# A change to a kernel

A Trainium2 kernel in raw Bass. Each change is traced through the code before it is run; then its result is given, and at the end why.

## The inputs

From the reference program:

~~~python
D_MODEL = 1024
BATCH = 1
SEQ = 256
DEPTH = 2
HEAD_DIM = 64
N_HEADS_A = D_MODEL // (2 * HEAD_DIM)
N_HEADS_B = D_MODEL // (2 * HEAD_DIM)
N_HEADS_C = D_MODEL // (2 * HEAD_DIM)
A_WIDTH = N_HEADS_A * HEAD_DIM
B_WIDTH = N_HEADS_B * HEAD_DIM
HYB_IN = 3 * A_WIDTH + 3 * B_WIDTH + N_HEADS_B
DIFF_QK = 2 * N_HEADS_C * HEAD_DIM
DIFF_V = N_HEADS_C * 2 * HEAD_DIM
D_FF = 2816
CONV_WIDTH = 3
ROPE_THETA = 10000.0
DILATED_PATTERNS = ((128, 1), (512, 4), (2048, 16))
BLOCK_Q = 128
NORM_EPS = 1e-6
SUBLN_EPS = 1e-5
N_EVEN = (DEPTH + 1) // 2
N_ODD = DEPTH // 2
CHUNK = 64
Q_BLOCK = 128
EPS = 1e-6
A_HEADS = 8
A_NOPE = 64
A_ROPE = 32
A_VDIM = 64
A_QLORA = 256
A_KVLORA = 128
B_HEADS = 4
B_DIM = 64
POOL_WINDOWS = (2, 4, 8, 16)
POOL_CH = 64
A_WIDTH_2 = A_HEADS * A_VDIM
B_WIDTH_2 = B_HEADS * B_DIM
C_WIDTH = len(POOL_WINDOWS) * POOL_CH
D_MIX = A_WIDTH_2 + B_WIDTH_2 + C_WIDTH
A_IN = A_QLORA + A_KVLORA + A_ROPE
B_IN = 3 * B_WIDTH_2
D_IN = A_IN + B_IN + C_WIDTH
def setup_inputs(seed=0):
    out = dict(first_inputs(seed))
    for name, value in second_inputs(seed + 1).items():
        if name != "x":
            out[name + "_2"] = value
    return out
def setup_inputs(seed=0):
    import zlib
    import numpy as np
    out = dict(_drawn_inputs(seed))
    spreads = {}
    factors = {'q_norm_g_2': 5.3,
     'kv_norm_g_2': 3.049,
     'final_g_2': 21.821,
     'pool_scale_2': 2.824,
     'b_group_2': 15.222}
    for name, (base, spread) in spreads.items():
        noise = np.random.default_rng([zlib.crc32(name.encode()), seed]).standard_normal(out[name].shape)
        drawn = base * np.exp(spread * noise) if base else spread * noise
        out[name] = __import__('jax').numpy.asarray(drawn.astype(out[name].dtype))
    for name, factor in factors.items():
        out[name] = (out[name] * factor).astype(out[name].dtype)
    return out
~~~

## The kernel

This version passes the check below. Parts that the changes do not touch are left out, as marked.

~~~python
import math
import numpy as np
import concourse.bass as bass
from concourse import mybir
from contextlib import ExitStack
F32 = mybir.dt.float32
F32R = mybir.dt.float32r
ALU = mybir.AluOpType
ACT = mybir.ActivationFunctionType
AX = mybir.AxisListType
P = 128
S = 256
NT = S // P
D = 1024
KT = D // P
HD = 64
DFF = 2816
FT = DFF // P
NFB = FT // 2
NE = 32
NG = 4
EG = NE // NG
DE = 256
LAYERS = 2
CH = 2048
RING = 3
AHEAD = 2
NEG = -1e30
# ... lines 29 to 37 left out
C_FFN = [C_HYB_OUT + 4, 0]
# ... lines 39 to 41 left out
C_LAYER = [C_FFN[1] + 3 * NFB, 0]
C_IN2, C_UQ, C_UKV, C_OUT2, C_ROUTER, C_MOE = 0, 6, 7, 8, 12, 13
C_PER_LAYER = C_MOE + 3 * NE
C_LAYER[1] = C_LAYER[0] + C_PER_LAYER
NCHUNK = C_LAYER[1] + C_PER_LAYER
def _columns(fields):
    at, out = 0, {}
    for name, n in fields:
        out[name] = (at, at + n)
        at += n
    return out, at
SMALL, SMALL_N = _columns([
    ("attn_g", 2 * KT), ("ffn_g", 2 * KT), ("norm1_g", 2 * KT), ("norm2_g", 2 * KT), ("c_g", 2 * 3),
    ("subln", 1), ("conv_b", 2 * FT), ("conv_w", 2 * 3 * FT), ("b_f", 1), ("router_b", 2 * (NG + NE)),
    ("pool_scale", 2 * 256), ("lam", 4 * HD), ("pool_w", 2 * 2 * HD)])
CONST, CONST_N = _columns([
# ... lines 58 to 64 stand in the diff
def t_layer(l, j):
    return 6 + 4 * l + j
def build(nc, x, stream, small, const, fgain, out):
    es = ExitStack()
    with es:
        def sb(name, shape, dt=F32):
            return es.enter_context(nc.sbuf_tensor(name, shape, dt))
        def sem(name):
            return es.enter_context(nc.semaphore(name))
        raw = sb("raw", [P, RING, CH])
        wh = sb("w_high", [P, RING, CH], F32R)
        wl = sb("w_low", [P, RING, CH], F32R)
        h = sb("residual", [P, NT, D])
        tok = sb("tok", [P, NT, D])
        xh = sb("x_high", [P, KT, S], F32R)
        xl = sb("x_low", [P, KT, S], F32R)
        ch = sb("c_high", [P, 3, S], F32R)
        cl = sb("c_low", [P, 3, S], F32R)
        qT = sb("qT", [P, 8, S])
        kT = sb("kT", [P, 8, S])
# ... lines 85 to 99 left out
        conv, gate = rope_a[:, :, 0:S], rope_a[:, :, S:2 * S]
        hid, dT = rope_b[:, :, 0:S], rope_b[:, :, S:2 * S]
        gh = sb("hid_high", [P, 2, 2, S], F32R)
        gl = sb("hid_low", [P, 2, 2, S], F32R)
# ... lines 104 to 118 left out
        f_w = [s[:, i * S:(i + 1) * S] for s, i in ((spare_c, 1), (spare_c, 2), (spare_s, 0), (spare_s, 1),
                                                    (spare_c, 0), (spare_s, 2))]
        spare_q = qk_tok[:, :, :].rearrange("p t d -> p (t d)")
# ... lines 122 to 128 stand in the diff
        chunk_in = [sem(f"chunk_in{i}") for i in range(RING)]
        w_high, w_low, chunk_used = map(sem, ("w_high_ready", "w_low_ready", "chunk_used"))
        ssq_ready, rstd_ready, tok_ready = map(sem, ("ssq_ready", "rstd_ready", "tok_ready"))
        pool_step = sem("pool_step")
        t_done, t_high, t_low = map(sem, ("t_done", "t_high_ready", "t_low_ready"))
        h_ready = sem("h_ready")
        dve_step, act_step = sem("dve_step"), sem("act_step")
        qk_tok_ready, qk_tr, qkT_ready, v_ready = map(sem, ("qk_tok_ready", "qk_transposed", "qkT_ready", "v_ready"))
        rope_ready = sem("rope_ready")
        f_done, f_tok_ready, f_trans, f_z, f_neg, f_ln, negc_ready = map(sem, (
            "forget_done", "forget_tok_ready", "forget_transposed", "forget_z_ready", "forget_neg_ready",
            "forget_ln_ready", "neg_c_ready"))
        s_done, nm_ready, p_ready, p_tr, pT_ready, pv_done, o_done = map(sem, (
            "scores_done", "neg_max_ready", "probs_ready", "probs_transposed", "probsT_ready", "pv_done", "o_done"))
        hss_ready, hrs_ready, lam_sum, lam_exp = map(sem, ("head_ssq_ready", "head_rstd_ready", "lam_sum", "lam_exp"))
        conv_init, conv_ready, silu_ready, hid_ready, g_high, g_low = map(sem, (
            "conv_init", "conv_ready", "silu_ready", "hid_ready", "hid_high_ready", "hid_low_ready"))
# ... lines 146 to 151 stand in the diff
            "stick_z_done", "stick_na_ready", "stick_ln_ready", "stick_sp_ready", "stick_cum_done",
            "stick_d_ready", "stick_a_ready", "stick_pv_done", "stick_o_done"))
        pool_d, pool_dT, pool_y = map(sem, ("pool_d_done", "pool_dT_ready", "pool_y_done"))
        r_done, r_sub, r_exp, r_dif, r_exp2, comb_ready = map(sem, (
            "router_done", "router_sub_ready", "router_exp_ready", "router_dif_ready", "router_exp2_ready", "combine_ready"))
        block = es.enter_context(nc.Block())
        def cs(name, a=0, b=None):
            lo, hi = CONST[name]
            return con[:, lo + a:hi if b is None else lo + b]
        def ps(name, a=0, b=None):
            lo, hi = SMALL[name]
            return sml[:, lo + a:hi if b is None else lo + b]
        ident = cs("ident")
        @block.sync
        def _(sync):
# ... lines 167 to 169 left out
            for c in range(RING):
                sync.dma_start(raw[:, c, :], stream[c]).then_inc(chunk_in[c], 16)
            sync.dma_start(fg[:, :], fgain[0]).then_inc(fg_in, 16)
            def load(c, u):
                sync.wait_ge(w_low, c - RING + 1)
# ... lines 175 to 183 left out
        def _(pool):
            step = [0]
            def link(ins):
                step[0] += 1
                ins.then_inc(pool_step, 1)
                pool.wait_ge(pool_step, step[0])
            def power(dst, src, n, scale, eps, ready):
                link(nc.gpsimd.tensor_scalar(msq[:, 0:n], src, scale, eps, ALU.mult, ALU.add))
                nc.gpsimd.tensor_tensor(dst, msq[:, 0:n], cs("minus_half", 0, n), ALU.pow).then_inc(ready, 1)
# ... lines 193 to 205 left out
            for l in range(LAYERS):
                rms()
                pool.wait_ge(c_ssq_ready, l + 1)
                link(nc.gpsimd.tensor_tensor(msq[:, 0:4], cssq[:, :], cs("inv_c"), ALU.mult))
# ... lines 210 to 215 stand in the diff
            step = [0]
            norm = [0]
            def link(ins):
                step[0] += 1
                ins.then_inc(act_step, 1)
                act.wait_ge(act_step, step[0])
            def split(c, off=0):
                if isinstance(off, int) and c + RING * off >= NCHUNK:
                    return
                u = c % RING
                act.wait_ge(chunk_in[u], (off + c // RING) * 16 + 16)
                if c >= RING or not isinstance(off, int):
                    act.wait_ge(chunk_used, off * RING + (c - RING + 1))
                nc.scalar.activation(wh[:, u, :], raw[:, u, :], ACT.Copy).then_inc(w_high, 1)
            def rms(residual):
                for t in range(NT):
                    if residual:
                        act.wait_ge(h_ready, 2 * (residual - 1) + t + 1)
# ... lines 234 to 238 left out
            def high(q, dst, gain, free):
                act.wait_ge(chunk_used, free) if free else None
                nk = dst.shape[1]
                for b in range(T_BANKS[q]):
                    act.wait_ge(t_done, T_BASE[q] + b + 1)
                    for k in range(2 * b, min(2 * b + 2, nk)):
                        ins = nc.scalar.activation(dst[:, k, :], B[4 + b][:, (k % 2) * S:(k % 2) * S + S], ACT.Copy,
                                                   scale=gain(k))
# ... lines 247 to 255 left out
            def copy_v(c, banks, at, src=None):
                act.wait_ge(chunk_used, c + 1)
                for t in range(NT):
                    nc.scalar.activation(v[:, t, at:at + 512], B[banks + t][:, :], ACT.Copy).then_inc(v_ready, 1)
# ... lines 260 to 279 left out
            def plain(c0, n):
                for c in range(c0, c0 + n):
                    split(c + AHEAD)
            def glu(l):
                c0 = C_FFN[l]
                nc_b, nc_w = SMALL["conv_b"][0] + l * FT, SMALL["conv_w"][0] + l * 3 * FT
                def tile(f, fi, u, c, off, lookahead):
                    act.wait_ge(chunk_used, off * RING + (c + 1))
                    if not isinstance(f, int) or f >= 2 or l:
                        act.wait_ge(hid_ready, fi - 1)
                    wcol = sml[:, bass.ds(f + (nc_w + 2 * FT), 1)]
                    bcol = sml[:, bass.ds(f + nc_b, 1)]
                    nc.scalar.activation(conv[:, u, :], B[4 + u][:, 0:S], ACT.Identity, bias=bcol,
                                         scale=wcol).then_inc(conv_init, 1)
                    if lookahead is not None:
                        split(lookahead, off)
                    act.wait_ge(conv_ready, fi * 2 + 2)
                    nc.scalar.activation(gate[:, u, :], conv[:, u, :], ACT.Silu).then_inc(silu_ready, 1)
                def high_part(fi, u, buf, free):
                    act.wait_ge(hid_ready, fi + 1)
                    if free is not None:
                        act.wait_ge(chunk_used, free)
                    nc.scalar.activation(gh[:, buf, u, :], hid[:, u, :], ACT.Copy).then_inc(g_high, 1)
# ... lines 303 to 308 left out
                with act.Fori(0, (NFB - 1) // 2) as i:
                    for j in range(2):
                        c = c0 + 2 + 3 * j
                        for u in range(2):
                            fi = i * 4 + (f0 + 2 + 2 * j + u)
                            f = i * 4 + (2 + 2 * j + u)
                            if u == 0:
                                split(c + AHEAD, i * 2)
                            tile(f, fi, u, c + u, i * 2, c + 1 + AHEAD if u == 0 else None)
                            high_part(fi, u, (1 + j) % 2, i * 6 + (c - 3))
                        split(c + 2 + AHEAD, i * 2)
# ... lines 320 to 349 stand in the diff
            act.wait_ge(const_in, 16)
            act.wait_ge(small_in, 16)
            high(T_L0, xh, lambda k: ps("attn_g", k, k + 1), 0)
            split(AHEAD)
# ... lines 354 to 378 left out
            for l in range(LAYERS):
# ... lines 380 to 383 left out
                act.wait_ge(chunk_used, c0 + 2)
# ... lines 385 to 431 left out
                high(t_layer(l, 3), xh, lambda k: ps("norm2_g", l * KT + k, l * KT + k + 1), c0 + C_ROUTER)
# ... lines 433 to 440 left out
        def _(dve):
            step = [0]
            tt, ts, stt = nc.vector.tensor_tensor, nc.vector.tensor_scalar, nc.vector.scalar_tensor_tensor
            def link(ins):
                step[0] += 1
                ins.then_inc(dve_step, 1)
                dve.wait_ge(dve_step, step[0])
            def split(c, off=0):
                if isinstance(off, int) and c + RING * off >= NCHUNK:
                    return
                u = c % RING
                dve.wait_ge(w_high, off * RING + (c + 1))
                tt(wl[:, u, :], raw[:, u, :], wh[:, u, :].bitcast(F32), ALU.subtract).then_inc(w_low, 1)
            def plain(c0, n):
                for c in range(c0, c0 + n):
                    split(c + AHEAD)
# ... lines 457 to 491 left out
            def attention(first, n, masks, scale, dv, diff, last):
# ... lines 493 to 506 left out
                def outputs(a):
# ... lines 508 to 511 left out
                    for t in range(NT):
                        z = B[4 + a % 2][:, t * dv:(t + 1) * dv]
                        col = (a // 2 if diff else a) * dv
# ... lines 515 to 530 left out
            def residual(c_of_half):
                for half in range(2):
                    dve.wait_ge(chunk_used, c_of_half[half] + 1)
                    for t in range(NT):
                        cols = slice(half * 512, half * 512 + 512)
                        ins = tt(h[:, t, cols], h[:, t, cols], B[2 * half + t][:, :], ALU.add)
                        if half:
                            ins.then_inc(h_ready, 1)
            def glu(l):
                c0 = C_FFN[l]
                cw = SMALL["conv_w"][0] + l * 3 * FT
                def tile(f, fi, u, buf):
# ... lines 543 to 551 left out
                    tt(hid[:, u, :], gate[:, u, :], B[4 + u][:, S:2 * S], ALU.mult).then_inc(hid_ready, 1)
                    dve.wait_ge(g_high, fi + 1)
                    tt(gl[:, buf, u, :], hid[:, u, :], gh[:, buf, u, :].bitcast(F32), ALU.subtract).then_inc(g_low, 1)
# ... lines 555 to 568 left out
                residual([c0 + 3 * NFB - 1] * 2)
            def route(l):
                A3 = lambda j, n: rw[:, j, 0:NT * n].rearrange("p (t e) -> p t e", t=NT)
                col = lambda j: rw[:, j, 0:NT]
                wide = lambda j, n: col(j).unsqueeze(2).broadcast_to([P, NT, n])
                io = lambda name, n: cs(name, 0, n).unsqueeze(1).broadcast_to([P, NT, n])
                def one_hot(src, best, eq, at, dst, n):
# ... lines 576 to 582 stand in the diff
                    ins = tt(rl[:, t, :], B[7][:, t * n:(t + 1) * n], ps("router_b", l * n, l * n + n), ALU.add)
# ... lines 584 to 601 stand in the diff
                dve.wait_ge(r_exp2, l + 1)
                link(ts(col(19), col(13), 1.0, None, ALU.add))
                link(nc.vector.reciprocal(col(19), col(19)))
                link(tt(col(20), col(19), col(18), ALU.mult))
# ... lines 606 to 641 stand in the diff
                for t in range(NT):
                    stt(h[:, t, :], h[:, t, :], rstd[:, t:t + 1], fg[:, :], ALU.mult, ALU.mult).then_inc(h_ready, 1)
            nc.vector.memset(zero[:, :].bitcast(F32), 0.0).then_inc(zero_ready, 1)
            split(0)
            split(1)
# ... lines 647 to 649 left out
            for j in range(2):
                lo = SMALL["lam"][0] + 2 * j * HD
                link(nc.vector.tensor_tensor_reduce(lamw[:, :], sml[:, lo:lo + HD], sml[:, lo + HD:lo + 2 * HD], 1.0, 0.0,
                                                    ALU.mult, ALU.add, lamb[:, j:j + 1]))
            ts(gain_sub[:, :], ps("subln"), 1.0 - LAM_INIT, None, ALU.mult).then_inc(lam_sum, 1)
# ... lines 655 to 660 left out
            stt(f_w[1], f_w[0], -1.0, f_w[0], ALU.mult, ALU.min).then_inc(f_neg, 1)
# ... lines 662 to 683 left out
            nc.vector.engine_nop().then_inc(tok_ready, 2)
# ... lines 685 to 778 left out
                low(t_layer(l, 3), xl, xh, lambda k: ps("norm2_g", l * KT + k, l * KT + k + 1))
# ... lines 780 to 784 left out
        def _(pe):
            mm = nc.tensor.matmul
            def product(o, ah, al, bh, bl, start, stop, **kw):
                mm(o, ah, bh, start=start, stop=False, **kw)
                mm(o, ah, bl, start=False, stop=False, **kw)
                return mm(o, al, bh, start=False, stop=stop, **kw)
# ... lines 791 to 846 left out
                def turn(a):
                    pe.wait_ge(p_ready, first + a + 1)
                    if a >= 2:
                        pe.wait_ge(pT_ready, first + a - 1)
                    for j in range(3):
                        ins = nc.tensor.transpose(B[2 + a % 2][:, j * P:(j + 1) * P], pr[:, a % 2, j * P:(j + 1) * P], ident)
                    ins.then_inc(p_tr, 1)
# ... lines 854 to 874 left out
            def clear():
                for i in range(4):
                    mm(B[i][:, :], zero[:, 0:P], zero[:, :], start=True, stop=False, skip_group_check=True)
            def down(c, off, buf, last):
                u = c % RING
                pe.wait_ge(w_low, off * RING + (c + 1))
                for half in range(2):
                    for t in range(NT):
                        for k in range(2):
                            lo = k * D + half * 512
                            ins = product(B[2 * half + t][:, :], gh[:, buf, k, t * P:(t + 1) * P],
                                          gl[:, buf, k, t * P:(t + 1) * P], wh[:, u, lo:lo + 512], wl[:, u, lo:lo + 512],
                                          False, last and k == 1, skip_group_check=True)
                ins.then_inc(chunk_used, 1)
            def glu(l):
                c0 = C_FFN[l]
                f0 = l * FT
                def up(fi, u, c, off):
                    if u is not None and (not isinstance(off, int) or c >= c0 + 2):
                        pe.wait_ge(hid_ready, fi - 1)
                    s = c % RING
                    pe.wait_ge(w_low, off * RING + (c + 1))
                    for g in range(2):
                        for k in range(KT):
                            lo = k * 2 * P + g * P
                            ins = product(B[4 + u][:, g * S:(g + 1) * S], wh[:, s, lo:lo + P], wl[:, s, lo:lo + P],
                                          xh[:, k, :], xl[:, k, :], k == 0, k == KT - 1)
                    ins.then_inc(chunk_used, 1)
# ... lines 903 to 905 left out
                with pe.Fori(0, (NFB - 1) // 2) as i:
                    for j in range(2):
                        c = c0 + 2 + 3 * j
                        for u in range(2):
                            up(i * 4 + (f0 + 2 + 2 * j + u), u, c + u, i * 2)
                        pe.wait_ge(g_low, i * 4 + (f0 + 2 * j + 2))
                        down(c + 2, i * 2, j, False)
                pe.wait_ge(g_low, f0 + FT)
# ... lines 914 to 954 stand in the diff
            def tokens_ready():
                toks[0] += 2
                return toks[0]
            transposes(T_L0, tok, tokens_ready())
            ready(T_L0)
            run(group(C_FB, 1, [B[5][:, 0:8], B[5][:, 8:16]], 8, kt=KT))
            mm(B[5][:, 16:24], zero[:, 0:P], zero[:, 0:8], start=True, stop=True).then_inc(f_done, 1)
# ... lines 962 to 994 left out
            for l in range(LAYERS):
# ... lines 996 to 1012 left out
                for g in range(2):
                    for t in range(NT):
                        for k in range(2):
                            lo = k * 768 + g * 384
# ... lines 1017 to 1066 left out
                for g in range(4):
                    r = slice((g % 2) * HD, (g % 2 + 1) * HD)
                    lo = SMALL["pool_w"][0] + l * 2 * HD + (g // 2) * HD
                    for t in range(NT):
                        at = t * P + (g // 2) * HD
# ... lines 1072 to 1090 left out
def _constants():
    f = np.float32
    con = np.zeros((P, CONST_N), f)
    def put(name, a):
        lo, hi = CONST[name]
        con[0:a.shape[0], lo:hi] = a.reshape(a.shape[0], hi - lo)
# ... lines 1097 to 1126 left out
    for w in (2, 4, 8, 16):
        m = np.where((lag >= 0) & (lag < w), 1.0 / np.minimum(t + 1, w), 0.0) - np.eye(S)
        m = m.T.astype(f)
        pools.append(np.concatenate([m[0:P, 0:S], m[P:S, P:S]], axis=1))
    put("pool", np.stack(pools, axis=1))
    put("sel", np.repeat(np.eye(8, dtype=f), P, axis=1))
# ... lines 1133 to 1138 stand in the diff
    out = np.zeros((NCHUNK, P, CH), np.float32)
    def tiles(w):
        return w.reshape(-1, P, w.shape[1]).transpose(1, 0, 2)
    def put(c, part):
        part = part.reshape(P, -1)
        out[c, :, 0:part.shape[1]] = part
    def columns(c, w, groups):
        for lo, hi in groups:
# ... lines 1147 to 1161 left out
    for l in range(LAYERS):
        up, down = a["ffn_w_up"][l], a["ffn_w_down"][l]
# ... lines 1164 to 1168 left out
        c0 = C_LAYER[l]
# ... lines 1170 to 1174 left out
        for e in range(NE):
            gate, up, down = (a[k][l, e // EG, e % EG] for k in ("w_gate_2", "w_up_2", "w_down_2"))
# ... lines 1177 to 1182 left out
def _small(a):
    small = np.zeros((P, SMALL_N), np.float32)
    def put(name, part):
        lo, hi = SMALL[name]
        small[0:part.shape[0], lo:hi] = part.reshape(part.shape[0], hi - lo)
# ... lines 1188 to 1220 left out
~~~

## The check

Each version is built for the chip and then run in the instruction-level simulator with its race detector on. The run must end, and the outputs must be finite and agree with the reference within bounds. A version can fail by a data race, a semaphore race, a deadlock, NaN or inf, wrong values, a read of memory that it has not written, or a refusal by the build. The simulator fills memory that was never written with NaN and refuses most reads of bytes that still belong to an earlier tile.

## Change 1, to the kernel above

~~~diff
--- before.py
+++ after.py
@@ -58,7 +58,8 @@
     ("ident", P), ("upper", P), ("ones", P), ("dilated", 384), ("causal", 384), ("chunked", 384),
     ("strict", 384), ("cos_q", NT * HD), ("sin_q", NT * HD), ("cos_k", NT * HD), ("sin_k", NT * HD),
     ("cos_m", NT * 32), ("sin_m", NT * 32), ("pool", 4 * 384), ("sel", 8 * P), ("iota", 8), ("iota64", 8),
-    ("minus_half", 16), ("inv_c", 4)])
+    ("minus_half", 16), ("inv_c", 4),
+    ("before", P), ("slot", P), ("chunk_of", 24)])
 T_BANKS = [4, 4, 4, 4, 4, 4] + [4, 2, 4, 4] * LAYERS
 T_BASE = [sum(T_BANKS[:q]) for q in range(len(T_BANKS) + 1)]
 T_L0, T_L0O, T_F0, T_L1, T_L1O, T_F1 = range(6)
@@ -122,7 +123,15 @@
         rw = spare_q[:, 0:384].rearrange("p (j n) -> p j n", j=24)
         rl = spare_q[:, 384:384 + NT * (NG + NE)].rearrange("p (t n) -> p t n", t=NT)
         rbig = spare_q[:, 512:512 + NT * NE].rearrange("p (t n) -> p t n", t=NT)
-        comb = sb("combine", [P, NT, NE])
+        comb = sb("combine", [P, NG, EG])
+        spare_v = v[:, :, :].rearrange("p t d -> p (t d)")
+        pick = spare_v[:, 0:NT * NG * P].rearrange("p (t g j) -> p t g j", t=NT, g=NG)
+        spread = spare_v[:, NT * NG * P:].rearrange("p (g t) -> p g t", g=NG)
+        ys = kT[:, 0:4, :].rearrange("p a s -> p (a s)")
+        x_over, hid_over = qT[:, 0:4, :].rearrange("p a s -> p (a s)").rearrange("p (k j) -> p k j", k=KT), qT[:, 4, :]
+        chunk_over = tok[:, :, :].rearrange("p t d -> p (t d)")
+        route_f = sb("route_values", [P, 32])
+        route_i = sb("route_integers", [P, 32], mybir.dt.int32)
         zero = sb("zero", [P, 512], F32R)
         B = [es.enter_context(nc.psum_tensor(f"bank{i}", [P, 512], F32)) for i in range(8)]
         x_in, const_in, small_in, fg_in, out_done = map(sem, ("x_in", "const_in", "small_in", "fg_in", "out_done"))
@@ -146,6 +155,13 @@
         m_silu, m_hid, m_tr, m_high, m_low = map(sem, (
             "expert_silu_ready", "expert_hid_ready", "expert_hid_transposed", "expert_high_ready", "expert_low_ready"))
         zero_ready = sem("zero_ready")
+        goh_ready, place_done, pick_ready, spread_done, spread_ready, share_ready, comb_done, route_ready = map(sem, (
+            "group_one_hot_ready", "places_done", "pick_ready", "spread_done", "spread_ready", "share_ready",
+            "combine_done", "route_ready"))
+        gx_done, gx_high, gx_low, ys_ready, sc_done, sc_read = map(sem, (
+            "slots_gathered", "slots_high_ready", "slots_low_ready", "group_result_ready", "scatter_done", "scatter_added"))
+        over_turn = [sem(f"overflow_turn{l}") for l in range(LAYERS)]
+        over_in = [sem(f"overflow_chunk_in{l}") for l in range(LAYERS)]
         c_ssq_ready, c_rstd_ready, c_tok_ready, mla_group, mla_q_copied = map(sem, (
             "c_ssq_ready", "c_rstd_ready", "c_tok_ready", "mla_group_done", "mla_q_copied"))
         z_done, na_ready, ln_ready, sp_ready, cum_done, d_ready, a_ready, spv_done, so_done = map(sem, (
@@ -210,6 +226,13 @@
                 link(nc.gpsimd.tensor_scalar(msq[:, 4:8], msq[:, 0:4], 1.0, EPS, ALU.mult, ALU.add))
                 nc.gpsimd.tensor_tensor(crs[:, :], msq[:, 4:8], cs("minus_half", 0, 4), ALU.pow).then_inc(c_rstd_ready, 1)
                 rms()
+                pool.wait_ge(route_ready, l + 1)
+                with pool.If(pool.value_load(route_i[0:1, 0:1], min_val=0, max_val=1)):
+                    for e in range(EG):
+                        for j in range(3):
+                            pool.wait_ge(over_turn[l], 3 + 7 * e + (0, 1, 2)[j] if e or j else 3)
+                            c = pool.value_load(route_i[0:1, 1 + j * EG + e:2 + j * EG + e], min_val=0, max_val=NCHUNK - 1)
+                            pool.dma_start(chunk_over, stream[bass.ds(c, 1)].squeeze(0)).then_inc(over_in[l], 16)
             rms()
         @block.scalar
         def _(act):
@@ -320,30 +343,83 @@
                 plain(c0 + 3 * NFB - 1, 1)
             def moe(l):
                 c0 = C_LAYER[l] + C_MOE
-                e0 = l * NE
-                def silus(e, c, off):
+                e0, g0 = l * NE, l * NG
+                def gathered(g):
+                    for b in range(2):
+                        act.wait_ge(gx_done, 2 * (g0 + g) + b + 1)
+                        for k in range(4 * b, 4 * b + 4):
+                            ins = nc.scalar.activation(xh[:, k, (g % 2) * P:(g % 2 + 1) * P],
+                                                       B[2 + b][:, (k % 4) * P:(k % 4 + 1) * P], ACT.Copy,
+                                                       scale=ps("norm2_g", l * KT + k, l * KT + k + 1))
+                        ins.then_inc(gx_high, 1)
+                def silu(e, c, off):
                     act.wait_ge(chunk_used, off * RING + (c + 1))
                     if not isinstance(e, int) or e > 0:
-                        act.wait_ge(m_hid, e * 2)
-                    for t in range(NT):
-                        nc.scalar.activation(gate[:, t, :], B[4 + t][:, 0:DE], ACT.Silu).then_inc(m_silu, 1)
+                        act.wait_ge(m_hid, e)
+                    nc.scalar.activation(gate[:, 0, :], B[4][:, 0:DE], ACT.Silu).then_inc(m_silu, 1)
                 def high_part(e):
                     act.wait_ge(m_tr, e + 1)
-                    nc.scalar.activation(gh[:, 0, :, :], B[6][:, :].rearrange("p (k s) -> p k s", k=2), ACT.Copy)\
+                    nc.scalar.activation(gh[:, 0, :, 0:P], B[6][:, 0:2 * P].rearrange("p (k s) -> p k s", k=2), ACT.Copy)\
                         .then_inc(m_high, 1)
                 def turn(i, c, off):
                     split(c + AHEAD, off)
                     high_part(i + e0)
                     split(c + 1 + AHEAD, off)
-                    silus(i + (e0 + 1), c + 1, off)
+                    silu(i + (e0 + 1), c + 1, off)
                     split(c + 2 + AHEAD, off)
-                plain(c0, 2)
-                silus(e0, c0 + 1, 0)
-                with act.Fori(0, NE - 2) as i:
-                    turn(i, c0 + 2, i)
-                turn(NE - 2, c0 + 2 + 3 * (NE - 2), 0)
+                def result(g, c):
+                    act.wait_ge(chunk_used, c + 1)
+                    if g0 + g:
+                        act.wait_ge(sc_done, 2 * (g0 + g))
+                    for half in range(2):
+                        ins = nc.scalar.activation(ys[:, half * 512:(half + 1) * 512], B[half][:, :], ACT.Copy)
+                    ins.then_inc(ys_ready, 1)
+                split(c0 + AHEAD)
+                act.wait_ge(spread_done, l + 1)
+                for b in range(2):
+                    ins = nc.scalar.activation(spread[:, 2 * b:2 * b + 2, :], B[2 + b][:, :].rearrange("p (g t) -> p g t", g=2),
+                                               ACT.Copy)
+                ins.then_inc(spread_ready, 1)
+                act.wait_ge(comb_done, l + 1)
+                nc.scalar.activation(comb[:, :, :], B[7][:, 0:NE].rearrange("p (g e) -> p g e", g=NG), ACT.Copy)\
+                    .then_inc(comb_ready, 1)
+                gathered(0)
+                split(c0 + 1 + AHEAD)
+                silu(e0, c0 + 1, 0)
+                gathered(1)
+                for g in range(NG):
+                    c = c0 + 2 + 3 * EG * g
+                    end = l == LAYERS - 1 and g == NG - 1
+                    with act.Fori(0, EG - 1 - end) as i:
+                        turn(i + EG * g, c, i)
+                    if end:
+                        turn(EG * (g + 1) - 2, c + 3 * (EG - 2), 0)
+                    c += 3 * (EG - 1)
+                    if g < NG - 1:
+                        turn(EG * (g + 1) - 1, c, 0)
+                        result(g, c + 2)
+                        if g + 2 < NG:
+                            gathered(g + 2)
                 split(c0 + 3 * NE - 1 + AHEAD)
                 high_part(e0 + NE - 1)
+                result(NG - 1, c0 + 3 * NE - 1)
+                with act.If(act.value_load(route_i[0:1, 0:1], min_val=0, max_val=1)):
+                    turn_is = over_turn[l]
+                    act.wait_ge(turn_is, 2)
+                    for k in range(KT):
+                        nc.scalar.activation(x_over[:, k, :], B[2 + k // 4][:, (k % 4) * P:(k % 4 + 1) * P], ACT.Copy,
+                                             scale=ps("norm2_g", l * KT + k, l * KT + k + 1))
+                    nc.scalar.activation(spread[:, 0, :], B[6][:, 0:S], ACT.Copy)
+                    nc.scalar.activation(comb[:, 0, :], B[7][:, 0:EG], ACT.Copy).then_inc(turn_is, 1)
+                    with act.Fori(0, EG) as e:
+                        act.wait_ge(turn_is, e * 7 + 5)
+                        nc.scalar.activation(gate[:, 0, :], B[4][:, 0:DE], ACT.Silu).then_inc(turn_is, 1)
+                        act.wait_ge(turn_is, e * 7 + 8)
+                        nc.scalar.activation(hid_over, B[6][:, 0:2 * P], ACT.Copy).then_inc(turn_is, 1)
+                    act.wait_ge(turn_is, 3 + 7 * EG)
+                    for half in range(2):
+                        ins = nc.scalar.activation(ys[:, half * 512:(half + 1) * 512], B[half][:, :], ACT.Copy)
+                    ins.then_inc(turn_is, 1)
             split(0)
             split(1)
             rms(0)
@@ -576,7 +652,7 @@
                     link(tt(A3(eq, n), src, wide(best, n), ALU.is_equal))
                     link(stt(A3(eq, n), A3(eq, n), -64.0, io("iota", n), ALU.mult, ALU.add))
                     link(nc.vector.tensor_reduce(col(at), A3(eq, n), AX.X, ALU.min))
-                    link(tt(A3(dst, n), io("iota64", n), wide(at, n), ALU.is_equal))
+                    return tt(A3(dst, n), io("iota64", n), wide(at, n), ALU.is_equal)
                 dve.wait_ge(r_done, l + 1)
                 n = NG + NE
                 for t in range(NT):
@@ -584,18 +660,28 @@
                 link(ins)
                 g_log = rl[:, :, 0:NG]
                 link(nc.vector.tensor_reduce(col(0), g_log, AX.X, ALU.max))
+                one_hot(g_log, 0, 3, 4, 5, NG).then_inc(goh_ready, 1)
                 tt(A3(1, NG), g_log, wide(0, NG), ALU.subtract).then_inc(r_sub, 1)
-                one_hot(g_log, 0, 3, 4, 5, NG)
+                dve.wait_ge(place_done, l + 1)
+                dve.wait_ge(goh_ready, l + 1)
+                at = B[7][:, 128:140]
+                link(tt(A3(6, NG), at[:, 0:8].rearrange("p (t g) -> p t g", t=NT), A3(5, NG), ALU.mult))
+                link(nc.vector.tensor_reduce(col(7), A3(6, NG), AX.X, ALU.add))
+                for g in range(NG):
+                    for t in range(NT):
+                        ins = ts(pick[:, t, g, :], cs("slot"), rw[:, 7, t:t + 1], rw[:, 5, t * NG + g:t * NG + g + 1],
+                                 ALU.is_equal, ALU.mult)
+                ins.then_inc(pick_ready, 1)
                 big = rbig[:, :, :].rearrange("p t (g e) -> p t g e", g=NG)
                 link(tt(big, rl[:, :, NG:].rearrange("p t (g e) -> p t g e", g=NG),
                         A3(5, NG).unsqueeze(3).broadcast_to([P, NT, NG, EG]), ALU.mult))
-                link(nc.vector.tensor_reduce(A3(6, EG), rbig[:, :, :].rearrange("p t (g e) -> p t e g", g=NG), AX.X, ALU.add))
-                link(nc.vector.tensor_reduce(col(7), A3(6, EG), AX.X, ALU.max))
-                one_hot(A3(6, EG), 7, 8, 9, 10, EG)
-                link(stt(A3(11, EG), A3(10, EG), NEG, A3(6, EG), ALU.mult, ALU.add))
+                link(nc.vector.tensor_reduce(A3(8, EG), rbig[:, :, :].rearrange("p t (g e) -> p t e g", g=NG), AX.X, ALU.add))
+                link(nc.vector.tensor_reduce(col(9), A3(8, EG), AX.X, ALU.max))
+                link(one_hot(A3(8, EG), 9, 3, 4, 10, EG))
+                link(stt(A3(11, EG), A3(10, EG), NEG, A3(8, EG), ALU.mult, ALU.add))
                 link(nc.vector.tensor_reduce(col(14), A3(11, EG), AX.X, ALU.max))
-                tt(col(12), col(14), col(7), ALU.subtract).then_inc(r_dif, 1)
-                one_hot(A3(11, EG), 14, 15, 16, 17, EG)
+                tt(col(12), col(14), col(9), ALU.subtract).then_inc(r_dif, 1)
+                link(one_hot(A3(11, EG), 14, 15, 16, 17, EG))
                 dve.wait_ge(r_exp, l + 1)
                 link(nc.vector.tensor_reduce(col(18), A3(2, NG), AX.X, ALU.add))
                 link(nc.vector.reciprocal(col(18), col(18)))
@@ -606,36 +692,91 @@
                 link(tt(col(21), col(20), col(13), ALU.mult))
                 tt(A3(22, EG), A3(10, EG), wide(20, EG), ALU.mult)
                 link(tt(A3(23, EG), A3(17, EG), wide(21, EG), ALU.mult))
-                link(tt(A3(22, EG), A3(22, EG), A3(23, EG), ALU.add))
-                link(tt(comb[:, :, :].rearrange("p t (g e) -> p t g e", g=NG),
-                        A3(5, NG).unsqueeze(3).broadcast_to([P, NT, NG, EG]),
-                        A3(22, EG).unsqueeze(2).broadcast_to([P, NT, NG, EG]), ALU.mult))
+                tt(A3(22, EG), A3(22, EG), A3(23, EG), ALU.add).then_inc(share_ready, 1)
+                f = route_f
+                link(ts(f[:, 28:32], at[:, 8:12], float(P), None, ALU.is_gt))
+                nc.vector.tensor_reduce(f[:, 0:1], f[:, 28:32], AX.X, ALU.max)
+                link(tt(f[:, 28:32], f[:, 28:32], cs("iota", 0, NG), ALU.mult))
+                link(nc.vector.tensor_reduce(f[:, 25:26], f[:, 28:32], AX.X, ALU.add))
+                link(ts(f[:, 25:26], f[:, 25:26], float(3 * EG), None, ALU.mult))
+                link(ts(f[:, 1:25], cs("chunk_of"), f[:, 25:26], None, ALU.add))
+                c0 = C_LAYER[l] + C_MOE
+                ts(f[:, 1:9], f[:, 1:9], 0.0, float(c0), ALU.max, ALU.add)
+                ts(f[:, 9:17], f[:, 9:17], 1.0, float(c0), ALU.max, ALU.add)
+                link(ts(f[:, 17:25], f[:, 17:25], float(3 * NE - 1), float(c0), ALU.min, ALU.add))
+                nc.vector.tensor_copy(route_i[:, 0:25], f[:, 0:25]).then_inc(route_ready, 1)
             def moe(l):
                 c0 = C_LAYER[l] + C_MOE
-                e0 = l * NE
-                def hids(e, el):
-                    for t in range(NT):
-                        dve.wait_ge(m_silu, e * 2 + (t + 1))
-                        stt(hid[:, t, :], gate[:, t, :], comb[:, t, bass.ds(el, 1)], B[4 + t][:, DE:2 * DE],
-                            ALU.mult, ALU.mult).then_inc(m_hid, 1)
+                e0, g0 = l * NE, l * NG
+                def gathered(g):
+                    for b in range(2):
+                        dve.wait_ge(gx_high, 2 * (g0 + g) + b + 1)
+                        for k in range(4 * b, 4 * b + 4):
+                            half = slice((g % 2) * P, (g % 2 + 1) * P)
+                            ins = stt(xl[:, k, half], B[2 + b][:, (k % 4) * P:(k % 4 + 1) * P],
+                                      ps("norm2_g", l * KT + k, l * KT + k + 1), xh[:, k, half].bitcast(F32),
+                                      ALU.mult, ALU.subtract)
+                        ins.then_inc(gx_low, 1)
+                def hidden(e, weight):
+                    dve.wait_ge(m_silu, e + 1)
+                    stt(hid[:, 0, :], gate[:, 0, :], weight, B[4][:, DE:2 * DE], ALU.mult, ALU.mult).then_inc(m_hid, 1)
                 def low_part(e):
                     dve.wait_ge(m_high, e + 1)
-                    tt(gl[:, 0, :, :], B[6][:, :].rearrange("p (k s) -> p k s", k=2),
-                       gh[:, 0, :, :].bitcast(F32), ALU.subtract).then_inc(m_low, 1)
-                def turn(i, c, off):
+                    tt(gl[:, 0, :, 0:P], B[6][:, 0:2 * P].rearrange("p (k s) -> p k s", k=2),
+                       gh[:, 0, :, 0:P].bitcast(F32), ALU.subtract).then_inc(m_low, 1)
+                def turn(e, c, off, weight):
                     split(c + AHEAD, off)
-                    low_part(i + e0)
+                    low_part(e)
                     split(c + 1 + AHEAD, off)
-                    hids(i + (e0 + 1), i + 1)
+                    hidden(e + 1, weight)
                     split(c + 2 + AHEAD, off)
-                plain(c0, 2)
-                hids(e0, 0)
-                with dve.Fori(0, NE - 2) as i:
-                    turn(i, c0 + 2, i)
-                turn(NE - 2, c0 + 2 + 3 * (NE - 2), 0)
+                def add(g):
+                    for half in range(2):
+                        dve.wait_ge(sc_done, 2 * (g0 + g) + half + 1)
+                        for t in range(NT):
+                            cols = slice(half * 512, half * 512 + 512)
+                            ins = tt(h[:, t, cols], h[:, t, cols], B[((5, 7), (2, 3))[half][t]][:, :], ALU.add)
+                        ins.then_inc(sc_read, 1)
+                        dve.wait_ge(sc_read, 2 * (g0 + g) + half + 1)
+                split(c0 + AHEAD)
+                gathered(0)
+                split(c0 + 1 + AHEAD)
+                dve.wait_ge(comb_ready, l + 1)
+                hidden(e0, comb[:, 0, 0:1])
+                gathered(1)
+                for g in range(NG):
+                    c = c0 + 2 + 3 * EG * g
+                    end = l == LAYERS - 1 and g == NG - 1
+                    with dve.Fori(0, EG - 1 - end) as i:
+                        turn(i + (e0 + EG * g), c, i, comb[:, g, bass.ds(i + 1, 1)])
+                    if end:
+                        turn(e0 + NE - 2, c + 3 * (EG - 2), 0, comb[:, g, EG - 1:EG])
+                    c += 3 * (EG - 1)
+                    if g < NG - 1:
+                        turn(e0 + EG * (g + 1) - 1, c, 0, comb[:, g + 1, 0:1])
+                        if g + 2 < NG:
+                            gathered(g + 2)
+                        add(g)
                 split(c0 + 3 * NE - 1 + AHEAD)
                 low_part(e0 + NE - 1)
-                residual([c0 + 3 * NE - 1] * 2)
+                add(NG - 1)
+                with dve.If(dve.value_load(route_i[0:1, 0:1], min_val=0, max_val=1)):
+                    turn_is = over_turn[l]
+                    for t in range(NT):
+                        ins = ts(pick[:, t, 0, :], cs("slot"), rw[:, 7, t:t + 1], -float(P), ALU.subtract, ALU.is_equal)
+                    ins.then_inc(turn_is, 1)
+                    with dve.Fori(0, EG) as e:
+                        dve.wait_ge(turn_is, e * 7 + 6)
+                        stt(hid[:, 0, :], gate[:, 0, :], comb[:, 0, bass.ds(e, 1)], B[4][:, DE:2 * DE], ALU.mult, ALU.mult)\
+                            .then_inc(turn_is, 1)
+                    dve.wait_ge(turn_is, 5 + 7 * EG)
+                    for half in range(2):
+                        for t in range(NT):
+                            cols = slice(half * 512, half * 512 + 512)
+                            ins = tt(h[:, t, cols], h[:, t, cols], B[((5, 7), (2, 3))[half][t]][:, :], ALU.add)
+                    ins.then_inc(turn_is, 1)
+                    dve.wait_ge(turn_is, 6 + 7 * EG)
+                nc.vector.engine_nop().then_inc(h_ready, 2)
             def gained(n, ready):
                 dve.wait_ge(rstd_ready, n + 1)
                 dve.wait_ge(fg_in, 16 * ready)
@@ -914,41 +1055,145 @@
                 down(c0 + 3 * NFB - 1, 0, 0, True)
             def moe(l):
                 c0 = C_LAYER[l] + C_MOE
-                e0 = l * NE
-                def up(e, c, off, between=None):
+                e0, g0 = l * NE, l * NG
+                def gather(g):
+                    if g >= 1:
+                        pe.wait_ge(gx_low, 2 * (g0 + g))
+                    for b in range(2):
+                        for k in range(4 * b, 4 * b + 4):
+                            for t in range(NT):
+                                ins = mm(B[2 + b][:, (k % 4) * P:(k % 4 + 1) * P], tok[:, t, k * P:(k + 1) * P],
+                                         pick[:, t, g, :], start=t == 0, stop=t == NT - 1)
+                        ins.then_inc(gx_done, 1)
+                def scatter(g):
+                    pe.wait_ge(ys_ready, g0 + g + 1)
+                    for half in range(2):
+                        if half:
+                            pe.wait_ge(gx_low, 2 * min(g0 + NG, g0 + g + 3))
+                        for t in range(NT):
+                            ins = mm(B[((5, 7), (2, 3))[half][t]][:, :], spread[:, g, t * P:(t + 1) * P],
+                                     ys[:, half * 512:(half + 1) * 512], start=True, stop=True)
+                        ins.then_inc(sc_done, 1)
+                def clear_sums():
+                    for half in range(2):
+                        mm(B[half][:, :], zero[:, 0:P], zero[:, :], start=True, stop=False, skip_group_check=True)
+                def up(e, c, off, g, between=None):
                     for j in range(2):
                         s = (c + j) % RING
                         pe.wait_ge(w_low, off * RING + (c + j + 1))
                         if j == 0 and e is not None:
-                            pe.wait_ge(m_hid, e * 2)
-                        for t in range(NT):
-                            for kk in range(4):
-                                k = 4 * j + kk
-                                ins = product(B[4 + t][:, :], xh[:, k, t * P:(t + 1) * P], xl[:, k, t * P:(t + 1) * P],
-                                              wh[:, s, kk * 512:(kk + 1) * 512], wl[:, s, kk * 512:(kk + 1) * 512],
-                                              k == 0, k == KT - 1)
+                            pe.wait_ge(m_hid, e)
+                        for kk in range(4):
+                            k = 4 * j + kk
+                            x_of = slice((g % 2) * P, (g % 2 + 1) * P)
+                            ins = product(B[4][:, :], xh[:, k, x_of], xl[:, k, x_of],
+                                          wh[:, s, kk * 512:(kk + 1) * 512], wl[:, s, kk * 512:(kk + 1) * 512],
+                                          k == 0, k == KT - 1)
                         ins.then_inc(chunk_used, 1)
                         if j == 0 and between is not None:
                             between()
                 def turn_hid(e):
-                    pe.wait_ge(m_hid, e * 2 + 2)
+                    pe.wait_ge(m_hid, e + 1)
                     for k in range(2):
+                        ins = nc.tensor.transpose(B[6][:, k * P:(k + 1) * P], hid[:, 0, k * P:(k + 1) * P], ident)
+                    ins.then_inc(m_tr, 1)
+                def down_sums(e, c, off, last):
+                    u = c % RING
+                    pe.wait_ge(m_low, e + 1)
+                    pe.wait_ge(w_low, off * RING + (c + 1))
+                    for half in range(2):
+                        for k in range(2):
+                            lo = k * D + half * 512
+                            ins = product(B[half][:, :], gh[:, 0, k, 0:P], gl[:, 0, k, 0:P], wh[:, u, lo:lo + 512],
+                                          wl[:, u, lo:lo + 512], False, last and k == 1, skip_group_check=True)
+                    ins.then_inc(chunk_used, 1)
+                def turn(e, c, off, g, last):
+                    up(e + 1, c, off, g, lambda: turn_hid(e))
+                    down_sums(e, c + 2, off, last)
+                pe.wait_ge(goh_ready, l + 1)
+                hot = [rw[:, 5, t * NG:(t + 1) * NG] for t in range(NT)]
+                o = B[7]
+                mm(o[:, 128:132], cs("before"), hot[0], start=True, stop=True)
+                mm(o[:, 132:136], cs("ones"), hot[0], start=True, stop=False)
+                mm(o[:, 132:136], cs("before"), hot[1], start=False, stop=True)
+                mm(o[:, 136:140], cs("ones"), hot[0], start=True, stop=False)
+                mm(o[:, 136:140], cs("ones"), hot[1], start=False, stop=True).then_inc(place_done, 1)
+                pe.wait_ge(pick_ready, l + 1)
+                for g in range(NG):
+                    for t in range(NT):
+                        at = (g % 2) * S + t * P
+                        ins = nc.tensor.transpose(B[2 + g // 2][:, at:at + P], pick[:, t, g, :], ident)
+                ins.then_inc(spread_done, 1)
+                pe.wait_ge(spread_ready, l + 1)
+                gather(0)
+                pe.wait_ge(share_ready, l + 1)
+                pe.wait_ge(route_ready, l + 1)
+                for g in range(NG):
+                    for t in range(NT):
+                        ins = mm(o[:, g * EG:(g + 1) * EG], pick[:, t, g, :], rw[:, 22, t * EG:(t + 1) * EG],
+                                 start=t == 0, stop=t == NT - 1)
+                ins.then_inc(comb_done, 1)
+                pe.wait_ge(gx_low, 2 * g0 + 2)
+                up(None, c0, 0, 0)
+                gather(1)
+                for g in range(NG):
+                    c = c0 + 2 + 3 * EG * g
+                    if g:
+                        pe.wait_ge(ys_ready, g0 + g)
+                    clear_sums()
+                    if g:
+                        scatter(g - 1)
+                    with pe.Fori(0, EG - 1) as i:
+                        turn(i + (e0 + EG * g), c, i, g, False)
+                    c += 3 * (EG - 1)
+                    if g < NG - 1:
+                        pe.wait_ge(gx_low, 2 * (g0 + g + 2))
+                        turn(e0 + EG * (g + 1) - 1, c, 0, g + 1, True)
+                        if g + 2 < NG:
+                            gather(g + 2)
+                turn_hid(e0 + NE - 1)
+                down_sums(e0 + NE - 1, c0 + 3 * NE - 1, 0, True)
+                scatter(NG - 1)
+                with pe.If(pe.value_load(route_i[0:1, 0:1], min_val=0, max_val=1)):
+                    turn_is = over_turn[l]
+                    pe.wait_ge(turn_is, 1)
+                    clear_sums()
+                    for k in range(KT):
                         for t in range(NT):
-                            at = k * S + t * P
-                            ins = nc.tensor.transpose(B[6][:, at:at + P], hid[:, t, k * P:(k + 1) * P], ident)
-                    ins.then_inc(m_tr, 1)
-                def turn(i, c, off):
-                    up(i + (e0 + 1), c, off, lambda: turn_hid(i + e0))
-                    pe.wait_ge(m_low, i + (e0 + 1))
-                    down(c + 2, off, 0, False)
-                clear()
-                up(None, c0, 0)
-                with pe.Fori(0, NE - 2) as i:
-                    turn(i, c0 + 2, i)
-                turn(NE - 2, c0 + 2 + 3 * (NE - 2), 0)
-                turn_hid(e0 + NE - 1)
-                pe.wait_ge(m_low, e0 + NE)
-                down(c0 + 3 * NE - 1, 0, 0, True)
+                            mm(B[2 + k // 4][:, (k % 4) * P:(k % 4 + 1) * P], tok[:, t, k * P:(k + 1) * P],
+                               pick[:, t, 0, :], start=t == 0, stop=t == NT - 1)
+                    for t in range(NT):
+                        nc.tensor.transpose(B[6][:, t * P:(t + 1) * P], pick[:, t, 0, :], ident)
+                    for t in range(NT):
+                        ins = mm(B[7][:, 0:EG], pick[:, t, 0, :], rw[:, 22, t * EG:(t + 1) * EG], start=t == 0, stop=t == NT - 1)
+                    ins.then_inc(turn_is, 1)
+                    pe.wait_ge(turn_is, 3)
+                    with pe.Fori(0, EG) as e:
+                        for j in range(2):
+                            pe.wait_ge(over_in[l], e * 48 + 16 * (j + 1))
+                            for kk in range(4):
+                                k = 4 * j + kk
+                                ins = mm(B[4][:, :], x_over[:, k, :], chunk_over[:, kk * 512:(kk + 1) * 512],
+                                         start=k == 0, stop=k == KT - 1)
+                            ins.then_inc(turn_is, 1)
+                        pe.wait_ge(turn_is, e * 7 + 7)
+                        for k in range(2):
+                            ins = nc.tensor.transpose(B[6][:, k * P:(k + 1) * P], hid[:, 0, k * P:(k + 1) * P], ident)
+                        ins.then_inc(turn_is, 1)
+                        pe.wait_ge(turn_is, e * 7 + 9)
+                        pe.wait_ge(over_in[l], e * 48 + 48)
+                        for half in range(2):
+                            for k in range(2):
+                                lo = k * D + half * 512
+                                ins = mm(B[half][:, :], hid_over[:, k * P:(k + 1) * P], chunk_over[:, lo:lo + 512],
+                                         start=False, stop=k == 1, skip_group_check=True)
+                        ins.then_inc(turn_is, 1)
+                    pe.wait_ge(turn_is, 4 + 7 * EG)
+                    for half in range(2):
+                        for t in range(NT):
+                            ins = mm(B[((5, 7), (2, 3))[half][t]][:, :], spread[:, 0, t * P:(t + 1) * P],
+                                     ys[:, half * 512:(half + 1) * 512], start=True, stop=True)
+                    ins.then_inc(turn_is, 1)
             pe.wait_ge(const_in, 16)
             pe.wait_ge(zero_ready, 1)
             toks = [0]
@@ -1133,6 +1378,10 @@
     put("iota", np.tile(np.arange(8, dtype=f), (P, 1)))
     put("iota64", np.tile(np.arange(8, dtype=f) - 64, (P, 1)))
     put("minus_half", np.full((P, 16), -0.5, f))
+    put("before", (i[:, None] < i[None, :]).astype(f))
+    put("slot", np.tile(np.arange(P, dtype=f), (P, 1)))
+    e = np.arange(EG, dtype=f)
+    put("chunk_of", np.tile(np.concatenate([3 * e - 1, 3 * e, 3 * e + 4]), (P, 1)))
     put("inv_c", np.tile(np.array([1 / 256, 1 / 128] * 2, f), (P, 1)))
     return con
 def _stream(a):
~~~

### Trace

1. Hunks in order.
- CONST gains `before`, `slot`, `chunk_of`.
- `comb` becomes [P,4,8]. `pick` and `spread` alias `v`, `ys` aliases `kT`, `x_over` and `hid_over` alias `qT`, `chunk_over` aliases `tok`. New `route_f`, `route_i`.
- Fourteen new semaphores, plus `over_turn[l]` and `over_in[l]`.
- Pool: waits `route_ready`, then an `If` on `route_i` with overflow DMAs.
- ACT `moe`: gather copies from B[2], B[3]; `silu` on B[4]; `result` from B[0], B[1]; overflow `If`.
- DVE `one_hot` returns its last instruction unlinked.
- DVE `route`: places from B[7][:,128:140], `pick`, `route_i`.
- DVE `moe`: `gathered`, `add` from B[5], B[7], B[2], B[3]; overflow `If`; `engine_nop` raises `h_ready` by 2.
- PE `moe`: place matmuls, transposes, gather, scatter, overflow `If`.
- Host constants filled.

2. Sizes. `pick` takes 2·4·128 = 1024 columns of `v`; `spread` takes the rest and needs 4·256 = 1024. The declaration of `v` is left out. Constant growth is 280 floats, small.

3. Same-engine links in `route`. `col(0)` is linked before `tt(A3(1, NG)...)`. `A3(5)` is read only after `dve.wait_ge(goh_ready, l + 1)`. `col(7)` is linked before the `ts(pick...)` scalars. Row 6 is reused no more after `col(7)`; row 8 replaces it. The reduce into `f[:, 0:1]` is unlinked and the next `tt` overwrites its input `f[:, 28:32]`; the Trainium skill, PSUM, states that the VectorE queue is strict FIFO, and the later link completes before `tensor_copy` reads `f[:, 0:1]`. The hazard is a same-engine write after read, small.

4. B[7] during routing. PE place matmuls wait `goh_ready`, which follows the linked reads of the router logits in B[7]. DVE reads `at` after `place_done`, last at `ts(f[:, 28:32], at[:, 8:12]...)`, linked, before `route_ready`. PE writes `comb` into B[7][:,0:32] after `pe.wait_ge(route_ready, l + 1)`. ACT reads it after `comb_done`. Each group in that bank ends before the next `start=True`, so no written-bits are lost.

5. B[2], B[3] between gather and scatter, layer 0. `gather(0)` follows `spread_ready`. `gather(1)` waits `gx_low` ≥ 2. `gather(2)` follows `turn(7)` and waits `gx_low` ≥ 4. `scatter(0)` half 1 waits 2·min(4,3) = 6, met by DVE `gathered(2)`, which stands before `add(0)`. `gather(3)` overwrites B[2], B[3] that `add(0)` read; no `sc_read` wait exists on PE. Does a chain order it? `add(0)` ends on `dve.wait_ge(sc_read, 2)`; DVE then raises `m_low` for expert 8 onward, and PE waits those before `gather(3)`. Ordered. `scatter(1)` and `scatter(2)` wait 8. `scatter(2)` against `add(1)` and `scatter(3)` against `add(2)` close by the same `m_low` chain.

6. Deadlock at a group boundary, g=0→1. ACT: `turn(7)`, `result(0)` waits `chunk_used` c+3 from PE's `down_sums(7)`, then `gathered(2)` needs `gather(2)`, which PE issues next. PE then waits `ys_ready` ≥ 1, met by `result(0)`. `turn(7)` on PE first waits `gx_low` ≥ 4, from `gathered(1)` early on. `result(1)` waits `sc_done` ≥ 2, given at the start of group 1. PE `up` at j=1 needs `w_low` for c+1, split two chunks ahead before `high_part`. No cycle appears.

7. Loop ends. Last layer, g=3: chunk c+2+AHEAD at trip i is c0+2+72+3i+4; i=6 gives c0+96 = NCHUNK, so ACT and DVE peel that turn and the int guard skips it. In the peeled turn c = c0+92: splits 94, 95, skip 96. PE's loop of 7 trips covers experts 24..30. In layer 0 the splits run into the next layer's chunks, followed by `split(c0 + 95 + AHEAD)`. Counts agree.

8. `xh` halves. `gathered(2)` overwrites half 0, read by `up(7)` in PE turn 6. `gx_done` for `gather(2)` comes from later matmuls; the Trainium skill, PSUM, states matmuls complete in program order. Closed. `gathered(0)` against the router's read of `xh` closes through `r_done`.

9. `gate` and B[4]. `silu(e+1)` waits `m_hid` ≥ e+1, after DVE read `gate`. DVE overwrites `hid` in `hidden(e+1)` after `low_part(e)` waited `m_high`, which follows `m_tr`. B[6]: `turn_hid(e+1)` follows `down_sums(e)`, which waited `m_low`. `clear_sums` waits `ys_ready` ≥ g0+g; for g=0 B[0], B[1] were last read by the attention residual, ordered through `h_ready` and the norm.

10. The branch value. Pool waits `route_ready`. PE waits it. ACT is ordered through `comb_done`. DVE wrote `route_i` and later waits `comb_ready`. In layer 1 DVE rewrites `route_i` long after all four loads, ordered through `h_ready` and the norms. Is the branch taken? It needs more than 128 of 256 tokens in one group. The factor `'b_group_2': 15.222` enlarges the group bias; the base spread is left out. One group holding a majority is plausible in at least one layer, so the overflow path is traced as live.

11. Overflow counter, e=0. DVE pick → 1, PE gather → 2, ACT copies → 3. Pool loads chunk j=0 at ≥ 3. PE j=0 → 4; pool loads j=1 at ≥ 4; PE j=1 → 5; pool loads j=2 at ≥ 5; ACT silu → 6, DVE → 7, PE transpose → 8, ACT → 9, PE down → 10 = 3+7, pool's wait for e=1. After e=7: 59; ACT 60, PE 61, DVE 62. Strictly a chain, and each `over_in` DMA is issued after the previous one was consumed.

12. Overflow entry on PE. PE waits `turn_is` ≥ 1, raised by DVE after `add(NG - 1)` and its `sc_read` wait, so B[2], B[3], B[7] are free. `clear_sums` follows `scatter(3)`, which waited `ys_ready`. The `ts` into `pick[:, t, 0]` follows `sc_done`. ACT overwrites `spread[:, 0]` and `comb[:, 0]` after value 2. The unlinked `x_over` copies precede the incrementing copy on a FIFO engine. Closed.

13. Overflow values. `slot − place == −128` selects places 128..255, which only the overflowing group has. `chunk_of`: gate-up first chunks 3e−1 clamped to 0, second 3e clamped to ≥ 1, down 3e+4 clamped to 95. The main stream order: expert 0 up at c0, c0+1; turn e has up(e+1) at 2+3e, 3+3e, down(e) at 4+3e. So up(E) = 3E−1, 3E, down 3E+4; E=31 gives 97, clamped to 95; E=30 gives 94. Matches the loop. The group offset is 24·g. `chunk_over` overwrites `tok`; the final `gained` works on `h`, and later norms rewrite `tok`. The gathers need `tok` to hold ungained normalised tokens, as the gain is applied in `gathered`; consistent with `high`.

14. Operands. New matmuls take fp32 on both sides; the builder's handling of `value_load` on PE and of waits inside `If` is not printed. B[0], B[1] accumulate after a zero matmul with `start=True`, in both paths.

15. Forecast. No certain fault was found. Possible ones, in order: a build refusal on registers or branches, then a race from the unlinked reduce on `f[:, 28:32]`. The riskiest new access is `gather(3)` overwriting B[2], B[3] after `add(0)`, closed by `dve.wait_ge(sc_read, 2 * (g0 + g) + half + 1)` and the later `m_low` waits. The version is expected to pass.

Verdict before the run: it passes the check (chance of passing: 57 in 100).

### Result

The version passed the check.

## Why change 1 passed

A near version deadlocked:

~~~text
DeadlockException: Deadlock detected!
simulate(): machine quiescent with 8 timeline(s) still parked — deadlock:
  The program has branches, so an instruction said to be still to come may never run.
  Core 0: ACT is stuck at I-2658 (EventSemaphore, just before kernel.py:252): chunk_in2 (Sem107) is 1680 and must be >= 1696. Everything found on this core that adds to it has run; SP I-91 (DMACopy, kernel.py:191) is the last in program order.
[cut]
~~~

From that version to this one:

~~~diff
--- before.py
+++ after.py
@@ -390,6 +390,9 @@
                 for g in range(NG):
                     c = c0 + 2 + 3 * EG * g
-                    with act.Fori(0, EG - 1) as i:
+                    end = l == LAYERS - 1 and g == NG - 1
+                    with act.Fori(0, EG - 1 - end) as i:
                         turn(i + EG * g, c, i)
+                    if end:
+                        turn(EG * (g + 1) - 2, c + 3 * (EG - 2), 0)
                     c += 3 * (EG - 1)
                     if g < NG - 1:
@@ -744,6 +747,9 @@
                 for g in range(NG):
                     c = c0 + 2 + 3 * EG * g
-                    with dve.Fori(0, EG - 1) as i:
+                    end = l == LAYERS - 1 and g == NG - 1
+                    with dve.Fori(0, EG - 1 - end) as i:
                         turn(i + (e0 + EG * g), c, i, comb[:, g, bass.ds(i + 1, 1)])
+                    if end:
+                        turn(e0 + NE - 2, c + 3 * (EG - 2), 0, comb[:, g, EG - 1:EG])
                     c += 3 * (EG - 1)
                     if g < NG - 1:
~~~

The tightest place is the weight lookahead at the end of the stream. The guard in `split` is `if isinstance(off, int) and c + RING * off >= NCHUNK: return`. Inside a `Fori` the offset is a loop value, so the guard does not act. This rule comes from the code.

In the last layer, group 3 starts at c = c0+2+72 = c0+74. The third split of trip i asks for chunk c0+78+3i. Trip 6 asks for c0+96, and with `c0 = C_LAYER[l] + C_MOE` and 3·32 = 96 expert chunks that is `NCHUNK`, a chunk that does not exist. The lines `end = l == LAYERS - 1 and g == NG - 1` and `Fori(0, EG - 1 - end)` peel that trip on ACT and DVE. It then runs with `off` 0 at c0+92, splits c0+94 and c0+95, and skips c0+96.

The near version ran all 7 trips in the loop. Its message shows ACT waiting for `chunk_in2` to reach 1696 while it stands at 1680, every load into that slot done. That is 105 loads of 16 against 106 needed: chunk 3·105+2 = 317. ACT splits chunks in order, so it had passed 315 and 316, and 317 is the first chunk never loaded, that is `NCHUNK`; its base constants are left out. DVE's peel removes the matching `w_high` wait; that hang is not run separately.

The trace in hindsight. Step 7 decided it: c0+96 = `NCHUNK` at i=6, peeled, splits 94 and 95.

Step 14 is false in "New matmuls take fp32 on both sides": `clear_sums` takes `zero`, and `down_sums` takes `gh`, `gl`, `wh` and `wl`, all declared `F32R`. This did not bear on the result. 

Left-out lines or guesses: step 2 (size of `v`), step 10 (whether the overflow branch is taken), steps 9 and 13 (norm chain, contents of `tok`), step 14 (builder). The result settles that the build accepts `value_load` and waits inside `If`, and that no race was reported for the unlinked reduce on `f[:, 28:32]`, which still stands in the passing version. It does not show that the overflow path ran, and settles nothing about the chip.

To carry over. When a change regroups a `Fori` loop whose body prefetches ahead and whose end guard acts only on Python integers, compute the lookahead index of the last trip of the last group in the last layer on every engine that prefetches, and check it against the total chunk count.
